# A change to a kernel

A Trainium2 kernel in raw Bass. Each change is traced through the code before it is run; then its result is given, and at the end why.

## The inputs

From the reference program:

~~~python
D_MODEL = 1024
BATCH = 1
SEQ = 256
DEPTH = 2
MIX_A = 512
SGU_GROUPS = 4
SGU_DG = MIX_A // SGU_GROUPS
CHUNK = 128
N_Q_HEADS = 8
N_KV_HEADS = 2
HEAD_DIM = 64
GQ = N_Q_HEADS // N_KV_HEADS
MIX_B = N_Q_HEADS * HEAD_DIM
MIX_WIDTH = MIX_A + MIX_B
WINDOW = 128
BLOCK = 128
N_BUCKETS = 32
MAX_DISTANCE = 128
D_FF = 2816
IN_COLS = 2 * MIX_A + MIX_B + 2 * N_KV_HEADS * HEAD_DIM
EPS = 1e-6
NEG_INF = -1e30
kernel_name = "hybrid_sgu_swa_macaron_encoder"
_drawn_inputs = setup_inputs
def setup_inputs(seed: int = 0) -> dict:
    key = jax.random.key(seed)
    ks = jax.random.split(key, 20)
    f = jnp.float32
    nrm = lambda k, shape, scale: jax.random.normal(k, shape, f) * scale
    gain = lambda k, shape: 1.0 + 0.05 * jax.random.normal(k, shape, f)
    return {
        "x": jax.random.normal(ks[0], (BATCH, SEQ, D_MODEL), f),
        "ffn1_norm": gain(ks[1], (DEPTH, D_MODEL)),
        "ffn1_w_in": nrm(ks[2], (DEPTH, D_MODEL, 2 * D_FF), D_MODEL ** -0.5),
        "ffn1_w_out": nrm(ks[3], (DEPTH, D_FF, D_MODEL), D_FF ** -0.5),
        "mix_norm": gain(ks[4], (DEPTH, D_MODEL)),
        "w_mix_in": nrm(ks[5], (DEPTH, D_MODEL, IN_COLS), D_MODEL ** -0.5),
        "sgu_norm": gain(ks[6], (DEPTH, MIX_A)),
        "sgu_w": nrm(ks[7], (DEPTH, SGU_GROUPS, CHUNK, CHUNK), 0.5 * CHUNK ** -0.5),
        "sgu_b": gain(ks[8], (DEPTH, SGU_GROUPS, CHUNK)),
        "q_norm": gain(ks[9], (DEPTH, HEAD_DIM)),
        "k_norm": gain(ks[10], (DEPTH, HEAD_DIM)),
        "sink": nrm(ks[11], (DEPTH, N_Q_HEADS), 0.5),
        "rel_bias": nrm(ks[12], (N_BUCKETS, N_Q_HEADS), 0.5),
        "w_mix_out": nrm(ks[13], (DEPTH, MIX_WIDTH, D_MODEL), MIX_WIDTH ** -0.5),
        "ffn2_norm": gain(ks[14], (DEPTH, D_MODEL)),
        "ffn2_w_in": nrm(ks[15], (DEPTH, D_MODEL, 2 * D_FF), D_MODEL ** -0.5),
        "ffn2_w_out": nrm(ks[16], (DEPTH, D_FF, D_MODEL), D_FF ** -0.5),
    }
def setup_inputs(seed=0):
    import zlib
    import numpy as np
    out = dict(_drawn_inputs(seed))
    spreads = {}
    factors = {'sgu_norm': 3.929, 'q_norm': 8.0, 'k_norm': 8.0, 'sink': 8.0}
    for name, (base, spread) in spreads.items():
        noise = np.random.default_rng([zlib.crc32(name.encode()), seed]).standard_normal(out[name].shape)
        drawn = base * np.exp(spread * noise) if base else spread * noise
        out[name] = __import__('jax').numpy.asarray(drawn.astype(out[name].dtype))
    for name, factor in factors.items():
        out[name] = (out[name] * factor).astype(out[name].dtype)
    return out
~~~

## The kernel

This version passes the check below. Parts that the changes do not touch are left out, as marked.

~~~python
from contextlib import ExitStack
import numpy as np
import concourse.bass as bass
from concourse import mybir
F32 = mybir.dt.float32
F32R = mybir.dt.float32r
BF16 = mybir.dt.bfloat16
ACT = mybir.ActivationFunctionType
ALU = mybir.AluOpType
AX_X = mybir.AxisListType.X
P = 128
EPS = 1e-6
NEG_INF = -1e30
WINDOW = 128
N_BUCKETS = 32
MAX_DISTANCE = 128
SLOTS = 6
RAW = 3
UNIT = 2048
FC = 256
LAYER_POS = 78
EMPTY = 44
BIAS_AFTER = 6
LAYER_UNITS = LAYER_POS - 1
FFN_BASE = (0, 45)
POS_KV, POS_Q, POS_V, POS_U, POS_OUT = 33, 34, 36, 38, 40
OUT_TILES = (4, 6, 0, 2)
RAW_UNITS = tuple(len([p for p in range(LAYER_POS) if p % RAW == r and p != EMPTY]) for r in range(RAW))
def nth(p):
    return p if p < EMPTY else p - 1
def pos_in(f, c, u):
    return FFN_BASE[f] + (u if c == 0 else 3 * c - 1 + u)
def pos_out(f, c):
    return FFN_BASE[f] + (3 * c + 4 if c < 10 else 32)
def bucket_of(rel):
    nb = N_BUCKETS // 2
    n = np.abs(rel)
    exact = nb // 2
    large = exact + (np.log(np.maximum(n, 1).astype(np.float32) / exact)
                     / np.log(MAX_DISTANCE / exact) * (nb - exact)).astype(np.int32)
    return (rel > 0).astype(np.int32) * nb + np.where(n < exact, n, np.minimum(large, nb - 1))
def runs_of_buckets():
    rel = np.arange(-WINDOW, WINDOW + 1)
    b = bucket_of(rel)
    cuts = [0] + [i for i in range(1, len(b)) if b[i] != b[i - 1]] + [len(b)]
    return [(int(rel[a]), int(rel[z - 1]) + 1, int(b[a])) for a, z in zip(cuts, cuts[1:])]
FILLS = ["ws", "k0", "q0", "k1", "q1", "p0a", "p0b", "p1a", "p1b", "p2a", "p2b", "o0", "p3a", "p3b", "a0", "o1", "a1"]
BY_ACT = [n for n in FILLS if not n.endswith("b")]
BY_DVE = [n for n in FILLS if n.endswith("b") or n[0] in "kqoa"]
PROJ = ["KV", "Q", "V", "U"]
TAKEN = ["KV0", "Q0", "KV1", "Q1", "V0", "V1", "U0", "U1"]
NORMED = ["K0", "Q0", "K1", "Q1", "V0", "V1"]
def encoder(nc, x, ffn1_norm, ffn1_w_in, ffn1_w_out, mix_norm, w_mix_in, sgu_norm, sgu_w, sgu_b,
            q_norm, k_norm, sink, rel_bias, w_mix_out, ffn2_norm, ffn2_w_in, ffn2_w_out, out):
    _, S, D = x.shape
    DEPTH = ffn1_w_in.shape[0]
    DFF = ffn1_w_out.shape[1]
    NCH = DFF // FC
    MIX_A = sgu_norm.shape[1]
    NG = sgu_w.shape[1]
    HD = q_norm.shape[1]
    NH = sink.shape[1]
    KT = D // P
# ... lines 64 to 70 left out
    RELS = 2 * S - 1
    bias_rows = nc.dram_tensor("bias_rows", (NH, P, RELS), F32, kind="Internal").ap()
    with ExitStack() as ctx:
        def sb(name, shape, dt=F32):
            return ctx.enter_context(nc.sbuf_tensor(name, shape, dt))
        def bank(name):
            return ctx.enter_context(nc.psum_tensor(name, [P, 512], F32))
        def sem(name):
            return ctx.enter_context(nc.semaphore(name))
        raw = sb("raw", [P, RAW, UNIT])
        w_hi = sb("w_hi", [P, SLOTS, UNIT], F32R)
        w_lo = sb("w_lo", [P, SLOTS, UNIT], F32R)
        xs = sb("xs", [P, 2, D])
        xT_hi = sb("xT_hi", [P, KT, S], F32R)
        xT_lo = sb("xT_lo", [P, KT, S], F32R)
        hT_hi = sb("hT_hi", [P, 2, 2, S], F32R)
        hT_lo = sb("hT_lo", [P, 2, 2, S], F32R)
# ... lines 88 to 107 left out
        ident = sb("ident", [P, P])
        NROW = 60
# ... lines 110 to 112 left out
        G_Q, G_K, G_B = 3 * KT, 3 * KT + 1, 3 * KT + 2
# ... lines 114 to 128 left out
        U = [bank("U0"), bank("U1")]
        acc = [[bank("C0"), bank("C1")], [bank("D0"), bank("D1")]]
        C0, C1 = acc[0]
        TR = [bank("TR0"), bank("TR1")]
        PROJ_BANK = {"KV0": U[0], "KV1": U[1], "Q0": C0, "Q1": C1, "V0": U[0], "V1": U[1],
                     "U0": acc[1][0], "U1": U[0]}
        PV, SG = acc[1][1], U[1]
# ... lines 136 to 150 left out
        lo_ready = sem("lo_ready")
        units_used = sem("units_used")
        gu_ready = sem("gu_ready")
        silu_done = sem("silu_done")
        h_done = sem("h_done")
        hT_psum = sem("hT_psum")
        hT_hi_done = sem("hT_hi_done")
        hT_lo_done = sem("hT_lo_done")
        acc_ready = sem("acc_ready")
        half_sum = sem("half_sum")
        x_new = sem("x_new")
# ... lines 162 to 164 left out
        xT_lo_done = sem("xT_lo_done")
# ... lines 166 to 189 left out
        def n_unit(L, p, j=0):
            return L * LAYER_UNITS + j * 6 + (nth(p) + 1)
        def n_used(L, p, j=0):
            return L * LAYER_UNITS + j * 6 + (SLOTS + nth(p) + 1)
        def n_slot_free(L, p, j=0):
            if p < SLOTS:
                return L * LAYER_UNITS + (p + 1)
            return n_used(L, p - SLOTS if p - SLOTS != EMPTY else p - 2 * SLOTS, j)
        def n_raw_free(L, p, j=0):
            if p < RAW:
                return L * LAYER_UNITS + (p + 1)
            q = p - RAW if p - RAW != EMPTY else p - 2 * RAW
            return L * LAYER_UNITS + j * 6 + (RAW + nth(q) + 1)
        def n_loaded(L, p, j=0):
            k = p // RAW - (1 if p > EMPTY and p % RAW == EMPTY % RAW else 0)
            return L * (32 * RAW_UNITS[p % RAW]) + j * 64 + 32 * (k + 1)
        def n_ffn(L, f, c, t, j=0):
            return L * (4 * NCH) + j * 4 + (2 * NCH * f + 2 * c + t + 1)
        def n_gu(L, f, c, j=0):
            return L * (2 * NCH) + j * 2 + (NCH * f + c + 1)
        def n_tran(L, q, t, half):
            return L * 12 + (4 * q + 2 * t + half + 1)
        def n_x_new(L, ph, t, half):
            return L * 12 + (4 * (ph + 1) + 2 * t + half + 1)
        def n_inv(L, q, t):
            return L * 6 + (2 * q + t + 1)
        def n_of(L, names, name):
            return L * len(names) + (names.index(name) + 1)
        block = ctx.enter_context(nc.Block())
        @block.sync
        def _(sp):
            def load(L, p, parts, j=0):
                sp.wait_ge(lo_ready, n_raw_free(L, p, j))
                sp.sem_inc(turns_sp, 1)
                dst = raw[:, p % RAW, :]
                for d, s in parts(dst):
                    sp.dma_start(d, s).then_inc(unit_loaded[p % RAW], 16)
            def load_in(L, f, c, u, j=0):
                def parts(dst):
                    d = dst.rearrange("p (k g n) -> p k g n", k=4, g=2)
                    for g in range(2):
                        cols = bass.ds(j * (2 * FC) + (g * DFF + c * FC), FC)
                        yield d[:, :, g, :], w_in[f][bass.ds(L, 1), :, 4 * u:4 * u + 4, cols][0]
                load(L, pos_in(f, c, u), parts, j)
            def load_out(L, f, c, j=0):
                def parts(dst):
                    for kk in range(2):
                        yield (dst[:, kk * D:(kk + 1) * D],
                               w_out[f][bass.ds(L, 1), :, bass.ds(j * 4 + (2 * c + kk), 1), :][0, :, 0, :])
                load(L, pos_out(f, c), parts, j)
            def load_mix(L, p, col, width, k0):
                def parts(dst):
                    n = UNIT // width // 2
                    d = dst.rearrange("p (k n) -> p k n", n=width)
                    for i in range(2):
                        yield (d[:, i * n:(i + 1) * n, :],
                               mix_in[bass.ds(L, 1), :, k0 + i * n:k0 + (i + 1) * n, col:col + width][0])
                load(L, p, parts)
            def load_mix_out(L, i):
                def parts(dst):
                    for kk in range(2):
                        yield dst[:, kk * D:(kk + 1) * D], mix_out[bass.ds(L, 1), :, OUT_TILES[i] + kk, :][0]
                load(L, POS_OUT + i, parts)
            def ffn_weights(L, f):
                def chunk(c, j=0):
                    load_in(L, f, c + 1, 0, j)
                    load_in(L, f, c + 1, 1, j)
                    load_out(L, f, c, j)
# ... lines 258 to 292 left out
            def step(ins, L=0, count=True):
                nonlocal steps
                steps += 1
                ins.then_inc(pool_step, 1)
                pool.wait_ge(pool_step, L * per_layer + steps)
# ... lines 298 to 312 left out
            def rsqrt(L, dst, src, tmp, n, width):
                pool.sem_inc(turns_pool, 1)
                step(pool.tensor_scalar(tmp, src, 1.0 / n, EPS, ALU.mult, ALU.add), L)
                return pool.tensor_tensor(dst, tmp, mhalf[:, 0:width], ALU.pow)
            def inverse_rms(L, q, t):
                pool.wait_ge(ms_done, n_inv(L, q, t))
                rsqrt(L, inv[:, t:t + 1], ms[:, t:t + 1], mean[:, 30 + t:31 + t], D, 1).then_inc(inv_done, 1)
            def squares(L, name, src, n):
                if name != "K0":
                    pool.wait_ge(sums_done, n_of(L, NORMED, NORMED[NORMED.index(name) - 1]))
                pool.wait_ge(proj_taken, n_of(L, TAKEN, name.replace("K", "KV")))
                pool.tensor_tensor(sq[:, 0:n], src, src, ALU.mult).then_inc(sq_done, 1)
            def norm(L, name, c0, groups, n):
                pool.wait_ge(sums_done, n_of(L, NORMED, name))
                return rsqrt(L, rstd[:, c0:c0 + groups], sums[:, c0:c0 + groups], mean[:, c0:c0 + groups], n, groups)
# ... lines 328 to 366 left out
        def _(act):
            def split(L, p, j=0):
                act.wait_ge(unit_loaded[p % RAW], n_loaded(L, p, j))
                act.wait_ge(units_used, n_slot_free(L, p, j))
                a = 0
                if p < 2:
                    a = UNIT // 2
                    act.activation(w_hi[:, p, 0:a], raw[:, p, 0:a], ACT.Copy).then_inc(half_hi, 1)
                act.activation(w_hi[:, p % SLOTS, a:], raw[:, p % RAW, a:], ACT.Copy).then_inc(hi_ready, 1)
            def silu(L, f, c, t, j=0):
                if t == 0:
                    act.wait_ge(gu_ready, n_gu(L, f, c, j))
                else:
                    act.wait_ge(units_used, n_used(L, pos_in(f, c, 1), j))
                if c == 0:
                    act.wait_ge(inv_done, n_inv(L, 2 * f, t))
                else:
                    act.wait_ge(h_done, n_ffn(L, f, c - 1, t, j))
                act.activation(gate[:, t, :], U[t][:, 0:FC], ACT.Silu, scale=inv[:, t:t + 1]).then_inc(silu_done, 1)
            def take_hT(L, f, c, t, j=0):
                act.wait_ge(hT_psum, n_ffn(L, f, c, t, j))
                act.activation(hT_hi[:, c % 2, :, t * P:(t + 1) * P],
                               TR[t][:, 0:FC].rearrange("p (k n) -> p k n", k=2), ACT.Copy).then_inc(hT_hi_done, 1)
            def sum_squares(L, ph, t):
                if ph < 0:
                    act.wait_ge(x_loaded[t], 16)
                else:
                    act.wait_ge(x_new, n_x_new(L, ph, t, 1))
                if ph >= 0 or t == 1:
                    act.wait_ge(ms_done, n_inv(L, ph + 1, t) - 1)
                act.activation(sq[:, :].bitcast(BF16), xs[:, t, :], ACT.Square, accum_out=ms[:, t:t + 1]).then_inc(ms_done, 1)
            def take_xT(L, q, t):
                for half in range(2):
                    act.wait_ge(xg_done, n_tran(L, q, t, half))
                    act.activation(xT_hi[:, 4 * half:4 * half + 4, t * P:(t + 1) * P],
                                   xg[:, half, :].rearrange("p (k n) -> p k n", k=4), ACT.Copy).then_inc(xT_hi_done, 1)
            def ffn(L, f, after):
                def chunk(c, j=0):
                    if c > 0:
                        silu(L, f, c - 1, 1, j)
                    split(L, pos_in(f, c + 1, 0), j)
                    if c > 0:
                        take_hT(L, f, c - 1, 0, j)
                        take_hT(L, f, c - 1, 1, j)
                    silu(L, f, c, 0, j)
                    split(L, pos_in(f, c + 1, 1), j)
                    split(L, pos_out(f, c), j)
                chunk(0)
                with act.Fori(0, 4) as j:
                    chunk(1, j)
                    chunk(2, j)
                chunk(9)
                silu(L, f, 9, 1)
                split(L, pos_out(f, 10))
                take_hT(L, f, 9, 0)
                take_hT(L, f, 9, 1)
                silu(L, f, 10, 0)
                if after is not None:
                    split(L, after[0])
                silu(L, f, 10, 1)
                take_hT(L, f, 10, 0)
                if after is None:
                    with act.If(L < DEPTH - 1):
                        split(L + 1, 0)
                        split(L + 1, 1)
                else:
                    split(L, after[1])
                take_hT(L, f, 10, 1)
                sum_squares(L, 2 * f, 0)
                if after is None:
                    with act.If(L < DEPTH - 1):
                        take_xT(L, 3, 0)
                else:
                    take_xT(L, 1, 0)
                    split(L, after[2])
                sum_squares(L, 2 * f, 1)
            def take(L, name, dst, func, width):
                t = int(name[-1])
                if t == 0:
                    act.wait_ge(proj_ready, n_of(L, PROJ, name[:-1]))
                else:
                    last = {"KV": POS_KV, "Q": POS_Q + 1, "V": POS_V + 1, "U": POS_U + 1}[name[:-1]]
                    act.wait_ge(units_used, n_used(L, last))
                if name[:-1] == "KV":
                    act.wait_ge(inv_done, n_inv(L, 1, t))
                act.activation(dst, PROJ_BANK[name][:, 0:width], func, scale=inv[:, t:t + 1]).then_inc(proj_taken, 1)
            def evacuate(L, name, dst, width=512, scale=1.0):
                n = FILLS.index(name)
                act.wait_ge(tr_filled, n_of(L, FILLS, name))
                src = TR[n % 2][:, 0:width]
                if len(dst.shape) == 3:
                    src = src.rearrange("p (k n) -> p k n", k=dst.shape[1])
                act.activation(dst, src, ACT.Copy, scale=scale).then_inc(tr_act, 1)
            def exps(L, r):
                t, half = divmod(r, 2)
                act.wait_ge(scores_biased, L * 4 + (r + 1))
                for i in range(4):
                    c = t * NH + 4 * half + i
                    act.activation(sc[:, r % 2, i, :], sc[:, r % 2, i, :], ACT.Exp, bias=nmx[:, c:c + 1],
                                   accum_out=den[:, c:c + 1])
                c = t * NH + 4 * half
                act.activation(esink[:, c:c + 4], sd[:, c:c + 4], ACT.Exp).then_inc(probs_ready, 1)
# ... lines 469 to 523 left out
        def _(dve):
            steps = 0
            per_layer = 0
            def step(ins, L=0):
                nonlocal steps
                steps += 1
                ins.then_inc(dve_step, 1)
                dve.wait_ge(dve_step, L * per_layer + steps)
            def split(L, p, j=0):
                a = 0
                if p < 2:
                    a = UNIT // 2
                    dve.wait_ge(half_hi, L * 2 + (p + 1))
                    dve.tensor_tensor(w_lo[:, p, 0:a], raw[:, p, 0:a], w_hi[:, p, 0:a].bitcast(F32),
                                      ALU.subtract).then_inc(half_lo, 1)
                dve.wait_ge(hi_ready, n_unit(L, p, j))
                dve.tensor_tensor(w_lo[:, p % SLOTS, a:], raw[:, p % RAW, a:], w_hi[:, p % SLOTS, a:].bitcast(F32),
                                  ALU.subtract).then_inc(lo_ready, 1)
            def mul(L, f, c, t, j=0):
                dve.wait_ge(silu_done, n_ffn(L, f, c, t, j))
                dve.scalar_tensor_tensor(out=h[:, t, :], in0=U[t][:, FC:2 * FC], scalar=inv[:, t:t + 1],
                                         in1=gate[:, t, :], op0=ALU.mult, op1=ALU.mult).then_inc(h_done, 1)
            def take_hT(L, f, c, t, j=0):
                dve.wait_ge(hT_hi_done, n_ffn(L, f, c, t, j))
                cols = slice(t * P, (t + 1) * P)
                dve.tensor_tensor(hT_lo[:, c % 2, :, cols], TR[t][:, 0:FC].rearrange("p (k n) -> p k n", k=2),
                                  hT_hi[:, c % 2, :, cols].bitcast(F32), ALU.subtract).then_inc(hT_lo_done, 1)
            def residual(L, ph, t):
                if t == 0:
                    dve.wait_ge(acc_ready, L * 3 + (ph + 1))
                elif ph == 1:
                    dve.wait_ge(units_used, n_used(L, POS_OUT + 3))
                else:
                    dve.wait_ge(half_sum, L * 2 + (ph // 2 + 1))
                for half in range(2):
                    if t == 1 and half == 1 and ph != 1:
                        dve.wait_ge(units_used, n_used(L, pos_out(ph // 2, 10)))
                        dve.sem_inc(turns_dve, 1)
                    xh = xs[:, t, half * 512:(half + 1) * 512]
                    dve.scalar_tensor_tensor(out=xh, in0=acc[t][half][:, :], scalar=1.0 if ph == 1 else 0.5, in1=xh,
                                             op0=ALU.mult, op1=ALU.add).then_inc(x_new, 1)
            def take_xT(L, q, t):
                g0 = {0: 2 * KT, 1: 0, 2: KT, 3: 2 * KT}[q]
                for half in range(2):
                    dve.wait_ge(xT_psum, n_tran(L, q, t, half))
                    gain = gcur[:, g0 + 4 * half:g0 + 4 * half + 4].unsqueeze(2).to_broadcast([P, 4, P])
                    dve.tensor_tensor(xg[:, half, :].rearrange("p (k n) -> p k n", k=4),
                                      TR[half][:, :].rearrange("p (k n) -> p k n", k=4), gain, ALU.mult).then_inc(xg_done, 1)
                for half in range(2):
                    dve.wait_ge(xT_hi_done, n_tran(L, q, t, half))
                    ks, cols = slice(4 * half, 4 * half + 4), slice(t * P, (t + 1) * P)
                    dve.tensor_tensor(xT_lo[:, ks, cols], xg[:, half, :].rearrange("p (k n) -> p k n", k=4),
                                      xT_hi[:, ks, cols].bitcast(F32), ALU.subtract).then_inc(xT_lo_done, 1)
            def layer_gains(L):
                for c, src in ((0, 2 * KT), (KT, 4 * KT), (2 * KT, KT)):
                    dve.tensor_copy(gcur[:, c:c + KT], gall[:, bass.ds(L * KT + src, KT)])
                dve.tensor_scalar(gcur[:, G_Q:G_Q + 1], gall[:, bass.ds(L + 48, 1)], float(HD) ** -0.5, None, ALU.mult)
                dve.tensor_copy(gcur[:, G_K:G_K + 1], gall[:, bass.ds(L + 50, 1)])
                step(dve.tensor_copy(gcur[:, G_B:G_B + NG], gall[:, bass.ds(L * NG + 52, NG)]), L)
            def ffn(L, f, after):
                def chunk(c, j=0):
                    if c > 0:
                        mul(L, f, c - 1, 1, j)
                    split(L, pos_in(f, c + 1, 0), j)
                    if c > 0:
                        take_hT(L, f, c - 1, 0, j)
                        take_hT(L, f, c - 1, 1, j)
                    else:
                        dve.wait_ge(inv_done, n_inv(L, 2 * f, 1))
                    mul(L, f, c, 0, j)
                    split(L, pos_in(f, c + 1, 1), j)
                    split(L, pos_out(f, c), j)
                chunk(0)
                with dve.Fori(0, 4) as j:
                    chunk(1, j)
                    chunk(2, j)
                if f == 0:
                    layer_gains(L)
                chunk(9)
                mul(L, f, 9, 1)
                split(L, pos_out(f, 10))
                take_hT(L, f, 9, 0)
                take_hT(L, f, 9, 1)
                mul(L, f, 10, 0)
                if after is not None:
                    split(L, after[0])
                mul(L, f, 10, 1)
                take_hT(L, f, 10, 0)
                if after is None:
                    with dve.If(L < DEPTH - 1):
                        split(L + 1, 0)
                        split(L + 1, 1)
                else:
                    split(L, after[1])
                take_hT(L, f, 10, 1)
                residual(L, 2 * f, 0)
                if after is None:
                    with dve.If(L < DEPTH - 1):
                        take_xT(L, 3, 0)
                else:
                    take_xT(L, 1, 0)
                residual(L, 2 * f, 1)
                if after is not None:
                    split(L, after[2])
            def sum_of(L, name, c0, groups, n):
                dve.wait_ge(sq_done, n_of(L, NORMED, name))
                dve.tensor_reduce(sums[:, c0:c0 + groups], sq[:, 0:groups * n].rearrange("p (g n) -> p g n", g=groups),
                                  AX_X, ALU.add).then_inc(sums_done, 1)
            def scale_k(L, t):
                dve.wait_ge(rstd_done, L * 2 + (t + 1))
                for g in range(2):
                    last = dve.tensor_scalar(kd[:, t, g, :].rearrange("p (a d) -> p a d", a=2),
                                             kv[:, t, g * HD:(g + 1) * HD].unsqueeze(1).to_broadcast([P, 2, HD]),
                                             rstd[:, 2 * t + g:2 * t + g + 1], None, ALU.mult)
                last.then_inc(k_normed, 1)
# ... lines 639 to 654 left out
            def evacuate(L, name, dst, src_hi=None):
                n = FILLS.index(name)
                if src_hi is None:
                    dve.wait_ge(tr_filled, n_of(L, FILLS, name))
                    dve.tensor_copy(dst, TR[n % 2][:, :]).then_inc(tr_dve, 1)
                else:
                    dve.wait_ge(tr_act, n_of(L, BY_ACT, name))
                    dve.tensor_tensor(dst, TR[n % 2][:, :].rearrange("p (k n) -> p k n", k=4), src_hi.bitcast(F32),
                                      ALU.subtract).then_inc(tr_dve, 1)
            def evacuate_lo(L, name, dst, hi, gain):
                n = FILLS.index(name)
                dve.wait_ge(tr_act, n_of(L, BY_ACT, name))
                dve.scalar_tensor_tensor(out=dst, in0=TR[n % 2][:, 0:dst.shape[1] * P].rearrange("p (k n) -> p k n", n=P),
                                         scalar=gain, in1=hi.bitcast(F32), op0=ALU.mult, op1=ALU.subtract
                                         ).then_inc(tr_dve, 1)
# ... lines 670 to 678 left out
            def gated(L, t):
                dve.wait_ge(sg_ready, L * 2 + (t + 1))
                dve.wait_ge(proj_taken, n_of(L, TAKEN, f"U{t}"))
                for g in range(NG):
                    cols = slice(g * P, (g + 1) * P)
                    last = dve.scalar_tensor_tensor(out=qs[:, t, cols], in0=SG[:, cols], scalar=gcur[:, G_B + g:G_B + g + 1],
                                                    in1=qs[:, t, cols], op0=ALU.add, op1=ALU.mult)
                last.then_inc(a_done, 1)
# ... lines 687 to 751 left out
        def _(pe):
            def split_ready(L, p, j=0):
                pe.wait_ge(lo_ready, L * LAYER_UNITS + j * 6 + (RAW + nth(p) + 1))
            def products(outs, x_hi, x_lo, slot, cols, start, stop):
                for out_, c in zip(outs, cols):
                    pe.matmul(out_, x_hi, w_hi[:, slot, c], start=start, stop=False)
                    pe.matmul(out_, x_hi, w_lo[:, slot, c], start=False, stop=False)
                for out_, c in zip(outs, cols):
                    last = pe.matmul(out_, x_lo, w_hi[:, slot, c], start=False, stop=stop)
                return last
            def project(L, p, t, u, dst, width, j=0):
                if p < 2:
                    pe.wait_ge(half_lo, L * 2 + (p + 1))
                else:
                    split_ready(L, p, j)
                n = UNIT // width
                for kk in range(n):
                    if p < 2 and kk == n // 2:
                        split_ready(L, p, j)
                    k = n * u + kk
                    last = products([dst], xT_hi[:, k, t * P:(t + 1) * P], xT_lo[:, k, t * P:(t + 1) * P], p % SLOTS,
                                    [slice(kk * width, (kk + 1) * width)], k == 0, k == KT - 1)
                if t == 1:
                    last.then_inc(units_used, 1)
                return last
            def sum_out(L, p, t, lhs_hi, lhs_lo, start, stop, j=0):
                split_ready(L, p, j)
                for kk in range(2):
                    last = products([acc[t][0][:, :], acc[t][1][:, :]], lhs_hi(kk), lhs_lo(kk), p % SLOTS,
                                    [slice(kk * D + n * 512, kk * D + (n + 1) * 512) for n in range(2)],
                                    start and kk == 0, stop and kk == 1)
                if t == 1:
                    last.then_inc(units_used, 1)
                return last
            def transpose_x(L, q, t):
                for half in range(2):
                    for i in range(4):
                        k = 4 * half + i
                        last = pe.transpose(TR[half][:, i * P:(i + 1) * P], xs[:, t, k * P:(k + 1) * P], ident[:, :])
                    last.then_inc(xT_psum, 1)
            def ffn(L, f):
                def enter(c, t, u, j=0):
                    if c == 0 and u == 0:
                        pe.wait_ge(xT_lo_done, n_tran(L, 2 * f, t, 1))
                    if c > 0 and u == 0:
                        pe.wait_ge(h_done, n_ffn(L, f, c - 1, t, j))
                    last = project(L, pos_in(f, c, u), t, u, U[t][:, :], 2 * FC, j)
                    if t == 0 and u == 1:
                        last.then_inc(gu_ready, 1)
                def transpose_h(c, t, j=0):
                    pe.wait_ge(h_done, n_ffn(L, f, c, t, j))
                    for kk in range(2):
                        last = pe.transpose(TR[t][:, kk * P:(kk + 1) * P], h[:, t, kk * P:(kk + 1) * P], ident[:, :])
                    last.then_inc(hT_psum, 1)
                def leave(c, t, j=0):
                    pe.wait_ge(hT_lo_done, n_ffn(L, f, c, t, j))
                    cols = slice(t * P, (t + 1) * P)
                    last = sum_out(L, pos_out(f, c), t, lambda kk: hT_hi[:, c % 2, kk, cols],
                                   lambda kk: hT_lo[:, c % 2, kk, cols], c == 0, c == NCH - 1, j)
                    if t == 0 and c == NCH - 1:
                        last.then_inc(acc_ready, 1)
                enter(0, 0, 0)
                if f == 1:
                    pe.wait_ge(x_new, n_x_new(L, 1, 1, 1))
                else:
                    pe.wait_ge(x_loaded[1], 16)
                    pe.wait_ge(x_new, n_x_new(L, -1, 1, 1))
                pe.wait_ge(xg_done, n_tran(L, 2 * f, 0, 1))
                transpose_x(L, 2 * f, 1)
                enter(0, 0, 1)
                enter(0, 1, 0)
                enter(0, 1, 1)
                def chunk(c, j=0):
                    enter(c, 0, 0, j)
                    enter(c, 0, 1, j)
                    transpose_h(c - 1, 0, j)
                    transpose_h(c - 1, 1, j)
                    enter(c, 1, 0, j)
                    enter(c, 1, 1, j)
                    leave(c - 1, 0, j)
                    leave(c - 1, 1, j)
                chunk(1)
                with pe.Fori(0, 3) as j:
                    chunk(2, j)
                    chunk(3, j)
                chunk(8)
                chunk(9)
                enter(10, 0, 0)
                enter(10, 0, 1)
                transpose_h(9, 0)
                transpose_h(9, 1)
                enter(10, 1, 0)
                enter(10, 1, 1)
                transpose_h(10, 0)
                leave(9, 0)
                leave(10, 0)
                transpose_h(10, 1)
                leave(9, 1)
                pe.wait_ge(x_new, n_x_new(L, 2 * f, 0, 1))
                pe.wait_ge(hT_lo_done, n_ffn(L, f, 10, 1))
                if f == 1:
                    with pe.If(L < DEPTH - 1):
                        transpose_x(L, 3, 0)
                else:
                    transpose_x(L, 1, 0)
                split_ready(L, pos_out(f, 10))
                for n in range(2):
                    for kk in range(2):
                        last = products([acc[1][n][:, :]], hT_hi[:, 0, kk, P:2 * P], hT_lo[:, 0, kk, P:2 * P],
                                        pos_out(f, 10) % SLOTS, [slice(kk * D + n * 512, kk * D + (n + 1) * 512)],
                                        False, kk == 1)
                    last.then_inc(half_sum if n == 0 else units_used, 1)
            def fill(L, name, blocks):
                n = FILLS.index(name)
                if n >= 2:
                    before = FILLS[n - 2]
                    if before in BY_DVE:
                        pe.wait_ge(tr_dve, n_of(L, BY_DVE, before))
                    else:
                        pe.wait_ge(tr_act, n_of(L, BY_ACT, before))
                else:
                    pe.wait_ge(xg_done, n_tran(L, 1, 1, n))
                for i, b in enumerate(blocks):
                    last = pe.transpose(TR[n % 2][:, i * P:(i + 1) * P], b, ident[:, :])
                last.then_inc(tr_filled, 1)
# ... lines 877 to 888 left out
            def probs_T(L, r):
                pe.wait_ge(probs_ready, L * 4 + (r + 1))
                for part in range(2):
                    fill(L, f"p{r}{'ab'[part]}", [sc[:, r % 2, 2 * part + i, b * P:(b + 1) * P]
                                                  for i in range(2) for b in range(2)])
# ... lines 894 to 904 left out
            def spatial(L, t):
                pe.wait_ge(v_normed, L * 2 + (t + 1))
                for g in range(NG):
                    cols = slice(g * P, (g + 1) * P)
                    last = pe.matmul(SG[:, cols], wsT[:, cols], gv[:, t, cols], start=True, stop=True)
                last.then_inc(sg_ready, 1)
            def tiles(v, t):
                return [v[:, t, i * P:(i + 1) * P] for i in range(4)]
            def mix_out_of(L, i, t):
                cols = slice(t * P, (t + 1) * P)
                return sum_out(L, POS_OUT + i, t, lambda kk: xT_hi[:, OUT_TILES[i] + kk, cols],
                               lambda kk: xT_lo[:, OUT_TILES[i] + kk, cols], i == 0, i == 3)
            def warm_up(n):
                for _ in range(n):
                    pe.matmul(C1[:, 0:P], ident[:, :], ident[:, :], start=True, stop=True)
# ... lines 920 to 1005 left out
_INS = ["x", "ffn1_norm", "ffn1_w_in", "ffn1_w_out", "mix_norm", "w_mix_in", "sgu_norm", "sgu_w", "sgu_b",
        "q_norm", "k_norm", "sink", "rel_bias", "w_mix_out", "ffn2_norm", "ffn2_w_in", "ffn2_w_out"]
def kernel(**inputs):
# ... lines 1009 to 1014 left out
    for name in _INS:
        a = _np.ascontiguousarray(inputs[name])
        arrays[f"in_{name}_dram"] = a
        args.append(nc.dram_tensor(f"in_{name}_dram", a.shape, _mybir.dt.from_np(a.dtype), kind="ExternalInput").ap())
    args.append(nc.dram_tensor("out_0_dram", arrays["in_x_dram"].shape, _mybir.dt.float32, kind="ExternalOutput").ap())
# ... lines 1020 to 1023 left out
~~~

## The check

Each version is built for the chip and then run in the instruction-level simulator with its race detector on. The run must end, and the outputs must be finite and agree with the reference within bounds. A version can fail by a data race, a semaphore race, a deadlock, NaN or inf, wrong values, a read of memory that it has not written, or a refusal by the build. The simulator fills memory that was never written with NaN and refuses most reads of bytes that still belong to an earlier tile. The race detector takes semaphore waits and drains, with what follows from them, as order. Queue order serves between TensorE's matmuls and transposes, except in the row-tile case below; on another engine it does not order a compute instruction's write after an earlier compute instruction's read, whatever the distance. It also counts as data races, when nothing orders them, two engines on one PSUM bank and 32-partition quadrant, reads included; two matmuls from different row tiles of one tiling mode into one bank and quadrant; and two Pool instructions in which different Q7 cores both read or both write the same 16 partitions, the cores being counted from each operand's start partition. A wait on an engine's compute instruction covers its earlier compute instructions. Most reads of SBUF or PSUM bytes last written under another tensor's name are refused, padding included.

## Change 1, to the kernel above

~~~diff
--- before.py
+++ after.py
@@ -151,6 +151,7 @@
         lo_ready = sem("lo_ready")
         units_used = sem("units_used")
         gu_ready = sem("gu_ready")
+        half_rows_in = sem("half_rows_in")
         silu_done = sem("silu_done")
         h_done = sem("h_done")
         hT_psum = sem("hT_psum")
@@ -205,8 +206,10 @@
             return L * (32 * RAW_UNITS[p % RAW]) + j * 64 + 32 * (k + 1)
         def n_ffn(L, f, c, t, j=0):
             return L * (4 * NCH) + j * 4 + (2 * NCH * f + 2 * c + t + 1)
-        def n_gu(L, f, c, j=0):
-            return L * (2 * NCH) + j * 2 + (NCH * f + c + 1)
+        def n_gu(L, f, c):
+            return L * 4 + (2 * f + c + 1)
+        def n_turn(L, f, c, leaving, j=0):
+            return L * (4 * (NCH - 2)) + j * 4 + (2 * (NCH - 2) * f + 2 * (c - 2) + leaving + 1)
         def n_tran(L, q, t, half):
             return L * 12 + (4 * q + 2 * t + half + 1)
         def n_x_new(L, ph, t, half):
@@ -215,6 +218,13 @@
             return L * 6 + (2 * q + t + 1)
         def n_of(L, names, name):
             return L * len(names) + (names.index(name) + 1)
+        def h_view(hT, c, i):
+            if c in (0, NCH - 1):
+                return hT[:, c % 2, :, i * P:(i + 1) * P]
+            return hT[:, c % 2, :, :].rearrange("p k m -> p (k m)").rearrange(
+                "p (b i n) -> p b i n", b=4, i=2)[:, :, i, :]
+        def tr_view(c, i):
+            return TR[i][:, 0:FC].rearrange("p (b n) -> p b n", b=2 if c in (0, NCH - 1) else 4)
         block = ctx.enter_context(nc.Block())
         @block.sync
         def _(sp):
@@ -374,8 +384,8 @@
                     act.activation(w_hi[:, p, 0:a], raw[:, p, 0:a], ACT.Copy).then_inc(half_hi, 1)
                 act.activation(w_hi[:, p % SLOTS, a:], raw[:, p % RAW, a:], ACT.Copy).then_inc(hi_ready, 1)
             def silu(L, f, c, t, j=0):
-                if t == 0:
-                    act.wait_ge(gu_ready, n_gu(L, f, c, j))
+                if c < 2 and t == 0:
+                    act.wait_ge(gu_ready, n_gu(L, f, c))
                 else:
                     act.wait_ge(units_used, n_used(L, pos_in(f, c, 1), j))
                 if c == 0:
@@ -383,10 +393,9 @@
                 else:
                     act.wait_ge(h_done, n_ffn(L, f, c - 1, t, j))
                 act.activation(gate[:, t, :], U[t][:, 0:FC], ACT.Silu, scale=inv[:, t:t + 1]).then_inc(silu_done, 1)
-            def take_hT(L, f, c, t, j=0):
-                act.wait_ge(hT_psum, n_ffn(L, f, c, t, j))
-                act.activation(hT_hi[:, c % 2, :, t * P:(t + 1) * P],
-                               TR[t][:, 0:FC].rearrange("p (k n) -> p k n", k=2), ACT.Copy).then_inc(hT_hi_done, 1)
+            def take_hT(L, f, c, i, j=0):
+                act.wait_ge(hT_psum, n_ffn(L, f, c, i, j))
+                act.activation(h_view(hT_hi, c, i), tr_view(c, i), ACT.Copy).then_inc(hT_hi_done, 1)
             def sum_squares(L, ph, t):
                 if ph < 0:
                     act.wait_ge(x_loaded[t], 16)
@@ -401,37 +410,49 @@
                     act.activation(xT_hi[:, 4 * half:4 * half + 4, t * P:(t + 1) * P],
                                    xg[:, half, :].rearrange("p (k n) -> p k n", k=4), ACT.Copy).then_inc(xT_hi_done, 1)
             def ffn(L, f, after):
+                def by_tile(c):
+                    if c > 0:
+                        silu(L, f, c - 1, 1)
+                    split(L, pos_in(f, c + 1, 0))
+                    if c > 0:
+                        take_hT(L, f, c - 1, 0)
+                        take_hT(L, f, c - 1, 1)
+                    silu(L, f, c, 0)
+                    split(L, pos_in(f, c + 1, 1))
+                    split(L, pos_out(f, c))
                 def chunk(c, j=0):
-                    if c > 0:
-                        silu(L, f, c - 1, 1, j)
+                    if c > 2:
+                        silu(L, f, c - 1, 0, j)
+                    silu(L, f, c - 1, 1, j)
                     split(L, pos_in(f, c + 1, 0), j)
-                    if c > 0:
-                        take_hT(L, f, c - 1, 0, j)
-                        take_hT(L, f, c - 1, 1, j)
-                    silu(L, f, c, 0, j)
                     split(L, pos_in(f, c + 1, 1), j)
+                    take_hT(L, f, c - 1, 0, j)
+                    take_hT(L, f, c - 1, 1, j)
                     split(L, pos_out(f, c), j)
-                chunk(0)
-                with act.Fori(0, 4) as j:
-                    chunk(1, j)
-                    chunk(2, j)
+                by_tile(0)
+                by_tile(1)
+                chunk(2)
+                with act.Fori(0, 3) as j:
+                    chunk(3, j)
+                    chunk(4, j)
                 chunk(9)
+                silu(L, f, 9, 0)
                 silu(L, f, 9, 1)
                 split(L, pos_out(f, 10))
                 take_hT(L, f, 9, 0)
                 take_hT(L, f, 9, 1)
-                silu(L, f, 10, 0)
-                if after is not None:
-                    split(L, after[0])
-                silu(L, f, 10, 1)
-                take_hT(L, f, 10, 0)
                 if after is None:
                     with act.If(L < DEPTH - 1):
                         split(L + 1, 0)
                         split(L + 1, 1)
                 else:
+                    split(L, after[0])
+                silu(L, f, 10, 0)
+                silu(L, f, 10, 1)
+                take_hT(L, f, 10, 0)
+                take_hT(L, f, 10, 1)
+                if after is not None:
                     split(L, after[1])
-                take_hT(L, f, 10, 1)
                 sum_squares(L, 2 * f, 0)
                 if after is None:
                     with act.If(L < DEPTH - 1):
@@ -543,11 +564,10 @@
                 dve.wait_ge(silu_done, n_ffn(L, f, c, t, j))
                 dve.scalar_tensor_tensor(out=h[:, t, :], in0=U[t][:, FC:2 * FC], scalar=inv[:, t:t + 1],
                                          in1=gate[:, t, :], op0=ALU.mult, op1=ALU.mult).then_inc(h_done, 1)
-            def take_hT(L, f, c, t, j=0):
-                dve.wait_ge(hT_hi_done, n_ffn(L, f, c, t, j))
-                cols = slice(t * P, (t + 1) * P)
-                dve.tensor_tensor(hT_lo[:, c % 2, :, cols], TR[t][:, 0:FC].rearrange("p (k n) -> p k n", k=2),
-                                  hT_hi[:, c % 2, :, cols].bitcast(F32), ALU.subtract).then_inc(hT_lo_done, 1)
+            def take_hT(L, f, c, i, j=0):
+                dve.wait_ge(hT_hi_done, n_ffn(L, f, c, i, j))
+                dve.tensor_tensor(h_view(hT_lo, c, i), tr_view(c, i), h_view(hT_hi, c, i).bitcast(F32),
+                                  ALU.subtract).then_inc(hT_lo_done, 1)
             def residual(L, ph, t):
                 if t == 0:
                     dve.wait_ge(acc_ready, L * 3 + (ph + 1))
@@ -581,41 +601,53 @@
                 dve.tensor_copy(gcur[:, G_K:G_K + 1], gall[:, bass.ds(L + 50, 1)])
                 step(dve.tensor_copy(gcur[:, G_B:G_B + NG], gall[:, bass.ds(L * NG + 52, NG)]), L)
             def ffn(L, f, after):
-                def chunk(c, j=0):
+                def by_tile(c):
                     if c > 0:
-                        mul(L, f, c - 1, 1, j)
-                    split(L, pos_in(f, c + 1, 0), j)
+                        mul(L, f, c - 1, 1)
+                    split(L, pos_in(f, c + 1, 0))
                     if c > 0:
-                        take_hT(L, f, c - 1, 0, j)
-                        take_hT(L, f, c - 1, 1, j)
+                        take_hT(L, f, c - 1, 0)
+                        take_hT(L, f, c - 1, 1)
                     else:
                         dve.wait_ge(inv_done, n_inv(L, 2 * f, 1))
-                    mul(L, f, c, 0, j)
+                    mul(L, f, c, 0)
+                    split(L, pos_in(f, c + 1, 1))
+                    split(L, pos_out(f, c))
+                def chunk(c, j=0):
+                    if c > 2:
+                        mul(L, f, c - 1, 0, j)
+                    mul(L, f, c - 1, 1, j)
+                    split(L, pos_in(f, c + 1, 0), j)
+                    take_hT(L, f, c - 1, 0, j)
+                    take_hT(L, f, c - 1, 1, j)
                     split(L, pos_in(f, c + 1, 1), j)
                     split(L, pos_out(f, c), j)
-                chunk(0)
-                with dve.Fori(0, 4) as j:
-                    chunk(1, j)
-                    chunk(2, j)
+                by_tile(0)
+                by_tile(1)
+                chunk(2)
+                with dve.Fori(0, 3) as j:
+                    chunk(3, j)
+                    chunk(4, j)
                 if f == 0:
                     layer_gains(L)
                 chunk(9)
+                mul(L, f, 9, 0)
                 mul(L, f, 9, 1)
                 split(L, pos_out(f, 10))
                 take_hT(L, f, 9, 0)
                 take_hT(L, f, 9, 1)
-                mul(L, f, 10, 0)
-                if after is not None:
-                    split(L, after[0])
-                mul(L, f, 10, 1)
-                take_hT(L, f, 10, 0)
                 if after is None:
                     with dve.If(L < DEPTH - 1):
                         split(L + 1, 0)
                         split(L + 1, 1)
                 else:
+                    split(L, after[0])
+                mul(L, f, 10, 0)
+                mul(L, f, 10, 1)
+                take_hT(L, f, 10, 0)
+                take_hT(L, f, 10, 1)
+                if after is not None:
                     split(L, after[1])
-                take_hT(L, f, 10, 1)
                 residual(L, 2 * f, 0)
                 if after is None:
                     with dve.If(L < DEPTH - 1):
@@ -783,6 +815,9 @@
                 if t == 1:
                     last.then_inc(units_used, 1)
                 return last
+            HP = P // 2
+            ROWS = (slice(0, HP), slice(HP, P))
+            PRODUCTS = ((0, 0), (0, 1), (1, 0))
             def transpose_x(L, q, t):
                 for half in range(2):
                     for i in range(4):
@@ -790,26 +825,79 @@
                         last = pe.transpose(TR[half][:, i * P:(i + 1) * P], xs[:, t, k * P:(k + 1) * P], ident[:, :])
                     last.then_inc(xT_psum, 1)
             def ffn(L, f):
-                def enter(c, t, u, j=0):
-                    if c == 0 and u == 0:
-                        pe.wait_ge(xT_lo_done, n_tran(L, 2 * f, t, 1))
-                    if c > 0 and u == 0:
-                        pe.wait_ge(h_done, n_ffn(L, f, c - 1, t, j))
-                    last = project(L, pos_in(f, c, u), t, u, U[t][:, :], 2 * FC, j)
+                def enter(c, t, u):
+                    if c == 0:
+                        pe.wait_ge(xT_lo_done, n_tran(L, 2 * f, t, u))
+                    elif u == 0:
+                        pe.wait_ge(h_done, n_ffn(L, f, c - 1, t))
+                    last = project(L, pos_in(f, c, u), t, u, U[t][:, :], 2 * FC)
                     if t == 0 and u == 1:
                         last.then_inc(gu_ready, 1)
-                def transpose_h(c, t, j=0):
-                    pe.wait_ge(h_done, n_ffn(L, f, c, t, j))
+                def enter_pair(c, u, swap, j=0):
+                    p = pos_in(f, c, u)
+                    if not swap:
+                        if u == 0:
+                            pe.wait_ge(h_done, n_ffn(L, f, c - 1, 1, j))
+                        split_ready(L, p, j)
+                    elif u == 0:
+                        pe.wait_ge(half_rows_in, n_turn(L, f, c, 0, j))
+                    for kk in range(4):
+                        k, cols = 4 * u + kk, slice(kk * 2 * FC, (kk + 1) * 2 * FC)
+                        for lo_x, lo_w in PRODUCTS:
+                            x_, w_ = (xT_lo if lo_x else xT_hi), (w_lo if lo_w else w_hi)
+                            for i in range(2):
+                                t = 1 - i if swap else i
+                                last = pe.matmul(U[t][:, :], x_[ROWS[i], k, t * P:(t + 1) * P], w_[ROWS[i], p % SLOTS, cols],
+                                                 start=not swap and k == 0 and not lo_x and not lo_w,
+                                                 stop=swap and k == KT - 1 and lo_x == 1)
+                    if swap:
+                        last.then_inc(units_used, 1)
+                    elif u == 1:
+                        last.then_inc(half_rows_in, 1)
+                def leave_pair(c, kks, swap, j=0):
+                    p = pos_out(f, c)
+                    if swap:
+                        pe.wait_ge(half_rows_in, n_turn(L, f, c + 1, 1, j))
+                    else:
+                        pe.wait_ge(hT_lo_done, n_ffn(L, f, c, 1, j))
+                        split_ready(L, p, j)
+                    for n in range(2):
+                        for kk in kks:
+                            for lo_h, lo_w in PRODUCTS:
+                                h_, w_ = (hT_lo if lo_h else hT_hi), (w_lo if lo_w else w_hi)
+                                for i in range(2):
+                                    t = 1 - i if swap else i
+                                    last = pe.matmul(acc[t][n][:, :], h_[ROWS[i], c % 2, kk, t * P:(t + 1) * P],
+                                                     w_[ROWS[i], p % SLOTS, kk * D + n * 512:kk * D + (n + 1) * 512],
+                                                     start=False, stop=False)
+                    if not swap:
+                        last.then_inc(half_rows_in, 1)
+                    return last
+                def transpose_h(c, t):
+                    pe.wait_ge(h_done, n_ffn(L, f, c, t))
                     for kk in range(2):
                         last = pe.transpose(TR[t][:, kk * P:(kk + 1) * P], h[:, t, kk * P:(kk + 1) * P], ident[:, :])
                     last.then_inc(hT_psum, 1)
-                def leave(c, t, j=0):
-                    pe.wait_ge(hT_lo_done, n_ffn(L, f, c, t, j))
-                    cols = slice(t * P, (t + 1) * P)
-                    last = sum_out(L, pos_out(f, c), t, lambda kk: hT_hi[:, c % 2, kk, cols],
-                                   lambda kk: hT_lo[:, c % 2, kk, cols], c == 0, c == NCH - 1, j)
-                    if t == 0 and c == NCH - 1:
-                        last.then_inc(acc_ready, 1)
+                def transpose_h_pair():
+                    for b in range(4):
+                        kk, t = divmod(b, 2)
+                        for i in range(2):
+                            last = pe.transpose(TR[i][:, b * HP:(b + 1) * HP], h[ROWS[i], t, kk * P:(kk + 1) * P],
+                                                ident[ROWS[i], ROWS[i]])
+                            if b == 3:
+                                last.then_inc(hT_psum, 1)
+                def leave(c, t, kks=(0, 1)):
+                    pe.wait_ge(hT_lo_done, n_ffn(L, f, c, t))
+                    p = pos_out(f, c)
+                    split_ready(L, p)
+                    for kk in kks:
+                        last = products([acc[t][0][:, :], acc[t][1][:, :]], hT_hi[:, c % 2, kk, t * P:(t + 1) * P],
+                                        hT_lo[:, c % 2, kk, t * P:(t + 1) * P], p % SLOTS,
+                                        [slice(kk * D + n * 512, kk * D + (n + 1) * 512) for n in range(2)],
+                                        c == 0 and kk == 0, c == NCH - 1 and kk == 1)
+                    if t == 1:
+                        last.then_inc(units_used, 1)
+                    return last
                 enter(0, 0, 0)
                 if f == 1:
                     pe.wait_ge(x_new, n_x_new(L, 1, 1, 1))
@@ -821,39 +909,39 @@
                 enter(0, 0, 1)
                 enter(0, 1, 0)
                 enter(0, 1, 1)
+                enter(1, 0, 0)
+                enter(1, 0, 1)
+                transpose_h(0, 0)
+                transpose_h(0, 1)
+                enter(1, 1, 0)
+                enter(1, 1, 1)
+                leave(0, 0)
+                leave(0, 1)
                 def chunk(c, j=0):
-                    enter(c, 0, 0, j)
-                    enter(c, 0, 1, j)
-                    transpose_h(c - 1, 0, j)
-                    transpose_h(c - 1, 1, j)
-                    enter(c, 1, 0, j)
-                    enter(c, 1, 1, j)
-                    leave(c - 1, 0, j)
-                    leave(c - 1, 1, j)
-                chunk(1)
+                    enter_pair(c, 0, False, j)
+                    transpose_h_pair()
+                    enter_pair(c, 1, False, j)
+                    leave_pair(c - 1, (0, 1), False, j)
+                    enter_pair(c, 0, True, j)
+                    enter_pair(c, 1, True, j)
+                    leave_pair(c - 1, (0, 1), True, j).then_inc(units_used, 1)
                 with pe.Fori(0, 3) as j:
                     chunk(2, j)
                     chunk(3, j)
                 chunk(8)
                 chunk(9)
-                enter(10, 0, 0)
-                enter(10, 0, 1)
-                transpose_h(9, 0)
-                transpose_h(9, 1)
-                enter(10, 1, 0)
-                enter(10, 1, 1)
+                enter_pair(10, 0, False)
+                transpose_h_pair()
+                enter_pair(10, 1, False)
+                leave_pair(9, (0,), False)
+                enter_pair(10, 0, True)
+                enter_pair(10, 1, True)
+                leave_pair(9, (0,), True)
+                leave(9, 0, (1,))
                 transpose_h(10, 0)
-                leave(9, 0)
-                leave(10, 0)
                 transpose_h(10, 1)
-                leave(9, 1)
-                pe.wait_ge(x_new, n_x_new(L, 2 * f, 0, 1))
-                pe.wait_ge(hT_lo_done, n_ffn(L, f, 10, 1))
-                if f == 1:
-                    with pe.If(L < DEPTH - 1):
-                        transpose_x(L, 3, 0)
-                else:
-                    transpose_x(L, 1, 0)
+                leave(9, 1, (1,))
+                leave(10, 0).then_inc(acc_ready, 1)
                 split_ready(L, pos_out(f, 10))
                 for n in range(2):
                     for kk in range(2):
@@ -861,6 +949,14 @@
                                         pos_out(f, 10) % SLOTS, [slice(kk * D + n * 512, kk * D + (n + 1) * 512)],
                                         False, kk == 1)
                     last.then_inc(half_sum if n == 0 else units_used, 1)
+                    if n == 0:
+                        pe.wait_ge(x_new, n_x_new(L, 2 * f, 0, 1))
+                        pe.wait_ge(hT_lo_done, n_ffn(L, f, 10, 1))
+                        if f == 1:
+                            with pe.If(L < DEPTH - 1):
+                                transpose_x(L, 3, 0)
+                        else:
+                            transpose_x(L, 1, 0)
             def fill(L, name, blocks):
                 n = FILLS.index(name)
                 if n >= 2:
~~~

### Trace

1. Diff in order.
   - Semaphores: new `half_rows_in`; `n_gu` is now `L*4 + 2f+c+1`; new `n_turn`.
   - Views: `h_view` and `tr_view` give tile halves for c = 0 and 10, row halves otherwise (hT_hi, hT_lo, TR).
   - ScalarE: `silu` waits on `gu_ready` only for c < 2, t = 0, else on `units_used`; `take_hT` uses the views; `ffn` becomes `by_tile(0)`, `by_tile(1)`, `chunk(2)`, a loop of 3, `chunk(9)`, and a reordered tail.
   - VectorE: the same reshaping.
   - TensorE: `enter` waits per half of xT; new `enter_pair`, `leave_pair` and `transpose_h_pair` on rows 0-63 and 64-127; `leave` takes `kks`; the tail is reordered. The waits on `x_new` and `hT_lo_done(10,1)` and the `transpose_x` move behind the n = 0 products of the last sum.

2. Views. In hT[:, c%2] the 2 x 256 columns flatten to 512, split as b=4, i=2, n=64, so an element is at b*128 + i*64 + n. With `kk, t = divmod(b, 2)` that is feature block kk, token t*128 + i*64 + n. The transpose of `h[ROWS[i], t, kk*P:(kk+1)*P]` is [128, 64] and lands at `TR[i][:, b*HP:(b+1)*HP]`. The two agree. The operands `h[ROWS[i]...]` and `ident[ROWS[i], ROWS[i]]` start together at partition 0 or 64, row tiles the Trainium skill (TensorE) allows.

3. `half_rows_in` counts. In chunk c the unswapped enter raises it to 2(c-2)+1 and the unswapped leave to 2(c-2)+2. For c=2 the waits are for 1 and 2; for c=3, 3 and 4; j=1 adds 4, so c=4 waits for 5 and 6; c=10 for 17 and 18. 2*(NCH-2) = 18 per ffn, 36 per layer. These match.

4. Do different row tiles meet in one bank unordered? Unswapped, rows 0-63 feed U[0] and rows 64-127 feed U[1]; swapped, the reverse. `pe.wait_ge(half_rows_in, n_turn(L, f, c, 0, j))` separates them, and a wait on the last matmul covers the earlier ones. From a swapped enter to the next unswapped one, `h_done(c-1,1)` follows `mul`, `silu` and `units_used` of in(c-1,1), raised by the last swapped matmul. For acc, the swapped leave waits `n_turn(c+1,1)`; the next unswapped leave waits `hT_lo_done`, which follows transposes queued after the previous swapped leave. Each pair of transposes writes separate TR banks. Ordered throughout.

5. From `leave_pair(9,(0,),True)` to `leave(9,0,(1,))`: a full 128-row matmul enters acc[0] after 64-row ones, with no new completion wait. The collision rule names different row tiles of one tiling mode; here the modes differ and the full tile includes both row groups. No finding.

6. Accumulation. `enter_pair` sets start only at unswapped k=0, high by high, once per U bank, over 512 columns. `leave(0,t)` opens each acc bank with start; later leaves use start=False. U[0] gets rows 0-63 then 64-127 of t=0; U[1] the reverse order. kk=0 of c=9 is done in pairs, kk=1 in full. No product is missing or doubled.

7. Unit counts. in(c,0), in(c,1), out(c-1) are positions 3c-1, 3c, 3c+1, and the swapped passes release them in that order. In ScalarE chunk 3, units 11, 12 and 13 need slots of 5, 6 and 7, that is in(2,0), in(2,1), out(1), all released by TensorE chunk 2. A middle trip shifts all by 6. At the tail, 32 needs 26, 33 needs 27 and 34 needs 28, all released by chunk 9. Raw slots: 33 needs `lo_ready` of 30, which VectorE does in chunk 9. At f=1, unit 0 of the next layer needs 77 more than 1, which is position 72, in(9,1); unit 1 needs position 73, out(8). No cycle appears.

8. VectorE interleaves `take_hT` before `split(in(c+1,1))`, while ScalarE does both splits first. ScalarE's second split needs raw of position 3c, cleared in VectorE's previous chunk. This closes without a deadlock.

9. Reuse of h, TR and hT. `mul(c,0)` for c >= 2 follows `silu(c,0)`, which waits for in(c,1), behind the transposes of h(c-1). For c=1, VectorE itself waits in `take_hT(0,...)` first. TR is rewritten after the leave that waited for `hT_lo_done(c-1,1)`, which also covers ScalarE's read. hT slot c%2 is rewritten after `hT_psum` of c, behind the leave of c-2. `leave(9,0,(1,))` asks only for half i=0, but `leave_pair(9,(0,),False)` already waited for i=1.

10. Does the final t=1 sum of chunk 10 have its input? For c=10, `take_hT(10,1)` writes columns 128-255 of hT_hi and hT_lo slot 0. The TensorE sequence is `transpose_h(10,0)`, `transpose_h(10,1)`, `leave(9,1,(1,))`, `leave(10,0).then_inc(acc_ready, 1)`, `split_ready`, then at n=0 `products([acc[1][n][:, :]], hT_hi[:, 0, kk, P:2 * P], hT_lo[:, 0, kk, P:2 * P], ...)`. The wait `pe.wait_ge(hT_lo_done, n_ffn(L, f, 10, 1))` now stands under `if n == 0:` after those products. Before the change it stood ahead of them.

11. Does another wait close it? For L=0, f=0, `leave(10,0)` waits for `hT_lo_done` >= n_ffn(10,0) = 21; the t=1 piece is counted at 22. `leave(9,1,(1,))` waits for 20. `split_ready(out(10))` waits on a VectorE subtract that precedes `take_hT(9,0)` in its queue. `h_done(10,1)` covers `mul(10,1)`, ahead of both chunk-10 takes. ScalarE's write of hT_hi for t=1 is covered only through VectorE's `take_hT(10,1)`. Nothing orders either write before the n=0 reads.

12. What the reads can see. Slot 0, columns 128-255, holds chunk 8's h, so early bytes are finite but stale. `leave(10,0)` runs 12 matmuls of 512 columns first, so the simulator's timing may well give right values. The missing order remains on every schedule. `transpose_x` after n=0 has its waits: `x_new(2f,0,1)` follows `acc_ready`, already raised, and TR is safe after the 22.

13. The remaining tail. `acc_ready`, `half_sum` and `units_used` are raised once each, in the residual's order. `enter(0,t,u)` waits for xT half u, and `project` reads k = 4u..4u+3, exactly that half. These close.

14. Weighing: the counts, views and row-tile hand-overs hold. The unordered reads of hT_hi and hT_lo for t=1 by the n=0 products, against ScalarE's and VectorE's writes, are met in the first layer's first ffn. Wrong values are possible but depend on timing; the race does not. The forecast is a data race on hT, SBUF.

Verdict before the run: it fails with a data race (chance of passing: 4 in 100).

### Result

The version failed with a data race.

~~~text
RaceCondition: Single-core race (core 0)
READ(hT_hi) without proper synchronization with prior op WRITE(hT_hi) which is Activation instruction #90, but this READ is only synchronized with Activation instructions through #89.
Prior Instruction I-1231 : ACT Activation wait:S[hT_psum]>=R[Activation_tmp_1228] out=[dt.float32r@hT_hi_set+128:[[1024, 128], [256, 2], [1, 128]]] in=[dt.float32@TR1_set:[[512, 128], [1, 256]], 0, 1, 0] func=ActivationFunctionType.Copy  update:S[hT_hi_done]++1
Current Instruction I-3701 :  PE Matmult wait:S[lo_ready]>=R[PE_tmp_3685] out=[dt.float32@D0_set:[[512, 128], [1, 512]]] in=[dt.float32r@w_hi_set+4096:[[12288, 128], [1, 512]], dt.float32r@hT_hi_set+128:[[1024, 128], [1, 128]]] start_tensor_calc=False stop_tensor_calc=False tile_size=(128, 128) tile_position=(0, 0) 
~~~

## Trying a fix

Steps 10 and 11 found this: I-3701 writes D0, `acc[1][0]`, from `hT_hi` at offset 128 and `w_hi` at 4096, slot 2. I-1231, Activation #90, copied TR1 there; the read is ordered only through #89. Both operands need the `hT_lo_done` wait before the n = 0 products.

~~~diff
--- before.py
+++ after.py
@@ -943,4 +943,5 @@
                 leave(9, 1, (1,))
                 leave(10, 0).then_inc(acc_ready, 1)
+                pe.wait_ge(hT_lo_done, n_ffn(L, f, 10, 1))
                 split_ready(L, pos_out(f, 10))
                 for n in range(2):
@@ -952,5 +953,4 @@
                     if n == 0:
                         pe.wait_ge(x_new, n_x_new(L, 2 * f, 0, 1))
-                        pe.wait_ge(hT_lo_done, n_ffn(L, f, 10, 1))
                         if f == 1:
                             with pe.If(L < DEPTH - 1):
~~~

VectorE's `take_hT(10, 1)` raises the awaited count after waiting for ScalarE's copy, so both t = 1 operands precede the first product, and TR stays covered for `transpose_x`. No deadlock follows: both takes need only transposes already queued, and nothing before them waits for `half_sum`. The `x_new` wait stays behind n = 0, as the change intended. The remaining risk is a second fault in the second ffn or the next layer. Chance of passing: 88 in 100.

The patched version passed the check.

The pass confirms that the order closes the race and that no second fault shows in this check; the patched version was not run on a chip. The patch cures the fault. It gives up only the overlap of the n = 0 products with the second take, which the data forbid. The takes also stand behind `split(L, after[0])` (or, where `after` is None, the two `split(L + 1, ...)` calls), `silu(L, f, 10, 0)`, `silu(L, f, 10, 1)` and both `mul` calls, but these are all passed once `transpose_h(10, 1)` has met its wait for `h_done`, so they add no condition to the forecast's "both takes need only transposes already queued".

## Why change 1 failed

Engines run in parallel and only semaphores order them, as the Trainium skill's architecture page says. Before the change, the wait for `n_ffn(L, f, 10, 1)` stood ahead of these products. VectorE's subtract waits for `hT_hi_done`, so that one wait covers both hT_hi and hT_lo. Without it a chip could read chunk 8's stale columns and give wrong sums; not run on a chip.

The trace in hindsight. The forecast was right, and by the true cause. Steps 10 and 11 decided it, and both hold. The message confirms the ScalarE write of hT_hi; the matching hT_lo race in step 11 follows from the code, but the message does not name it.

The patched version keeps the row-tile hand-overs, the `half_rows_in` counts and the full-array sums after 64-row ones. Its pass settles the doubts of steps 3 to 9 for this check, including step 5, and leaves the chip unsettled. Step 12's remark on timing was not tested by itself.

To carry over. When a change moves a wait past other instructions, check every read and write among them that the wait guarded, not only those of the instruction that it moves with: here one wait on `hT_lo_done` protected both the TR banks and the hT operands of the next products.
